# A change to a kernel

A Trainium2 kernel in raw Bass. Each change is traced through the code before it is run; then its result is given, and at the end why.

## The inputs

From the reference program:

~~~python
D_MODEL = 2048
BATCH = 1
SEQ = 256
DEPTH = 1
HEAD_DIM = 128
D_MIX = D_MODEL
N_MIX_HEADS = D_MIX // HEAD_DIM
N_GMLP_GROUPS = N_MIX_HEADS // 4
N_RET_HEADS = (N_MIX_HEADS - N_GMLP_GROUPS) // 2
N_MLA_HEADS = N_MIX_HEADS - N_GMLP_GROUPS - N_RET_HEADS
RET_WIDTH = N_RET_HEADS * HEAD_DIM
MLA_WIDTH = N_MLA_HEADS * HEAD_DIM
GMLP_WIDTH = N_GMLP_GROUPS * HEAD_DIM
Q_LORA_RANK = D_MODEL // 4
KV_LORA_RANK = 512
QK_NOPE_DIM = 128
QK_ROPE_DIM = 64
V_HEAD_DIM = HEAD_DIM
QK_HEAD_DIM = QK_NOPE_DIM + QK_ROPE_DIM
CHUNK = 128
BLOCK_Q = 128
D_FF = ((8 * D_MODEL // 3 + 255) // 256) * 256
ROPE_BASE = 10000.0
EPS = 1e-6
IN_SIZES = [RET_WIDTH, RET_WIDTH, RET_WIDTH, RET_WIDTH,
            Q_LORA_RANK, KV_LORA_RANK, QK_ROPE_DIM,
            GMLP_WIDTH, GMLP_WIDTH]
IN_SPLITS = [int(s) for s in np.cumsum(IN_SIZES)[:-1]]
D_IN = int(sum(IN_SIZES))
kernel_name = "hybrid_retention_mla_gmlp_swiglu"
_drawn_inputs = setup_inputs
def setup_inputs(seed: int = 0) -> dict:
    key = jax.random.key(seed)
    ks = jax.random.split(key, 20)
    f32 = jnp.float32
    def w(k, shape, fan_in):
        return jax.random.normal(k, shape, f32) * (fan_in ** -0.5)
    def gain(k, shape):
        return 1.0 + 0.02 * jax.random.normal(k, shape, f32)
    L = DEPTH
    tri = jnp.tril(jnp.ones((CHUNK, CHUNK), f32))
    w_s = jax.random.normal(ks[10], (L, N_GMLP_GROUPS, CHUNK, CHUNK), f32) * (CHUNK ** -0.5) * tri
    return {
        "x": jax.random.normal(ks[0], (BATCH, SEQ, D_MODEL), f32),
        "positions": jnp.broadcast_to(jnp.arange(SEQ, dtype=jnp.int32), (BATCH, SEQ)),
        "attn_norm": gain(ks[1], (L, D_MODEL)),
        "w_in": w(ks[2], (L, D_MODEL, D_IN), D_MODEL),
        "mla_q_norm": gain(ks[3], (L, Q_LORA_RANK)),
        "w_uq": w(ks[4], (L, Q_LORA_RANK, N_MLA_HEADS * QK_HEAD_DIM), Q_LORA_RANK),
        "mla_kv_norm": gain(ks[5], (L, KV_LORA_RANK)),
        "w_ukv": w(ks[6], (L, KV_LORA_RANK, N_MLA_HEADS * (QK_NOPE_DIM + V_HEAD_DIM)), KV_LORA_RANK),
        "gmlp_v_norm": gain(ks[7], (L, GMLP_WIDTH)),
        "gmlp_w_s": w_s,
        "gmlp_b_s": 1.0 + 0.02 * jax.random.normal(ks[11], (L, N_GMLP_GROUPS, CHUNK), f32),
        "mix_norm": gain(ks[12], (L, D_MIX)),
        "w_out": w(ks[13], (L, D_MIX, D_MODEL), D_MIX),
        "ffn_norm": gain(ks[14], (L, D_MODEL)),
        "w_gate": w(ks[15], (L, D_MODEL, D_FF), D_MODEL),
        "w_up": w(ks[16], (L, D_MODEL, D_FF), D_MODEL),
        "w_down": w(ks[17], (L, D_FF, D_MODEL), D_FF),
        "final_norm": gain(ks[18], (D_MODEL,)),
    }
def setup_inputs(seed=0):
    import zlib
    import numpy as np
    out = dict(_drawn_inputs(seed))
    spreads = {}
    factors = {'mla_q_norm': 6.444,
     'mla_kv_norm': 4.258,
     'gmlp_v_norm': 8.0,
     'gmlp_b_s': 8.0,
     'mix_norm': 4.099,
     'ffn_norm': 4.75,
     'final_norm': 2.828}
    for name, (base, spread) in spreads.items():
        noise = np.random.default_rng([zlib.crc32(name.encode()), seed]).standard_normal(out[name].shape)
        drawn = base * np.exp(spread * noise) if base else spread * noise
        out[name] = __import__('jax').numpy.asarray(drawn.astype(out[name].dtype))
    for name, factor in factors.items():
        out[name] = (out[name] * factor).astype(out[name].dtype)
    return out
~~~

## The kernel

This version passes the check below. Parts that the changes do not touch are left out, as marked.

~~~python
from contextlib import ExitStack
import numpy as np
import concourse.bass as bass
from concourse import mybir
F32 = mybir.dt.float32
F32R = mybir.dt.float32r
I32 = mybir.dt.int32
ACT = mybir.ActivationFunctionType
ALU = mybir.AluOpType
AX = mybir.AxisListType
P = 128
TOK = 2
D = 2048
KT = D // P
COLS = 512
KC = 4
RING = 4
AHEAD = 3
RH, MH, GH = 6, 6, 4
QK = 192
PE_W = 64
D_FF = 5632
FS = D_FF // COLS
HKT = D_FF // P
EPS = 1e-6
G_ATTN, G_Q, G_KV, G_MIX, G_FFN, G_BS, G_ROWS = 0, 16, 20, 24, 40, 56, 60
C0 = 24
UQ0 = 36
UKV0 = 39
G0 = 42
O0 = 50
FF0 = 66
FB = KT // 2
DN0 = FF0 + FS * FB
N_CHUNKS = DN0 + HKT
SUMS = (0, 2, 4)
NS = len(SUMS)
ACT_OUT = 768
C_BASE, GU_BASE, GV_BASE = 3072, 4160, 4672
C_W = [512, 288, 288]
OUT_ORDER = [(0, 0), (1, 0), (0, 1), (1, 1), (0, 2), (1, 2), (0, 3), (1, 3)] + [
    (s, g) for s in (2, 3) for g in range(4)]
READERS = {"rt": "a", "rs": "v", "ro": "a", "cq": "av", "ck": "av", "pt": "a",
           "ms": "v", "ptr": "a", "mo": "a", "gs": "v", "yt": "av", "xt2": "av", "xs2": "a"}
UNITS = {}
X_PIECES = [(0, 2), (2, 4), (4, 8), (8, 12), (12, 16)]
def put(step, *units):
    UNITS.setdefault(step, []).extend(units)
# ... lines 49 to 55 left out
put(38, ("yt", 0))
put(39, ("yt", 1), ("yt", 2))
put(40, ("pt", 0), ("pt", 1))
MS0 = 42
for _s in range(MS0, MS0 + MH + 2):
    for _kind, _lag in (("mo", 2), ("ptr", 1), ("ms", 0)):
        if 0 <= _s - MS0 - _lag < MH:
            put(_s, (_kind, _s - MS0 - _lag))
put(49, ("gs", 0))
put(50, ("gs", 1))
put(51, ("yt", 3), ("yt", 4), ("yt", 5))
put(54, ("yt", 6), ("yt", 7))
for _step, _pairs in ((58, (0, 1)), (59, (2, 3)), (62, (4, 5)), (FF0, (6, 7))):
    put(_step, *(("xs2" if _pair in SUMS else "xt2", _pair) for _pair in _pairs))
XS_SPLIT = {59: 0, 60: 1, 63: 2}
MID = 51
ORDER = [u for s in sorted(UNITS) for u in UNITS[s]]
INDEX = {u: n for n, u in enumerate(ORDER)}
def read_by(engine, n):
    return sum(engine in READERS[u[0]] for u in ORDER[:n + 1])
def build(nc, t):
    with ExitStack() as ctx:
        base = (nc.sbuf_base + 31) // 32 * 32
        def at(name, offset, shape, dt=F32):
            return nc.alloc_sbuf_tensor_at(name, [P, *shape], dt, offset=base + offset)
        def sem(name):
            return ctx.enter_context(nc.semaphore(name))
        K = 1024
        raw = [at(f"raw{i}", 8 * K * i, [KC, COLS]) for i in range(RING)]
        w_lo = [at(f"w_lo{i}", 8 * K * i, [KC, COLS], F32R) for i in range(RING)]
# ... lines 86 to 88 left out
        t_hi = [at(f"t_hi{i}", 80 * K + 8 * K * i, [4, COLS], F32R) for i in range(2)]
        xin = at("xin", 96 * K, [TOK, D])
        xT_hi = at("xT_hi", 112 * K, [KT, 2 * P], F32R)
        xT_lo = at("xT_lo", 128 * K, [KT, 2 * P], F32R)
        xT_raw = at("xT_raw", 128 * K, [KT, 2 * P])
        xp_hi, xp_lo, offset = [], [], 112 * K
        for p in range(FB):
            blocks = [7, P] if p in SUMS else [2, 2 * P]
            size = 4 * blocks[0] * blocks[1]
            xp_hi.append(at(f"xp_hi{p}", offset, blocks, F32R))
            xp_lo.append(at(f"xp_lo{p}", offset + size, blocks, F32R))
            offset += 2 * size
        H0 = 153 * K
        assert offset <= H0
        hid = at("hid", H0, [HKT, 2 * P])
        mix = at("mix", H0 + 44 * K, [4, COLS])
        gate = at("gate", H0 + 52 * K, [TOK, COLS])
        xf = at("xf", H0 + 56 * K, [8, P])
        dx_hi = [at(f"dx_hi{i}", H0 + 56 * K + 2 * K * i, [2 * P], F32R) for i in range(RING)]
        dx_lo = [at(f"dx_lo{i}", H0 + 57 * K + 2 * K * i, [2 * P], F32R) for i in range(RING)]
        yT_hi = at("yT_hi", H0, [KT, 2 * P], F32R)
        yT_lo = at("yT_lo", H0 + 16 * K, [KT, 2 * P], F32R)
        ckT_hi, ckT_lo = at("ckT_hi", H0 + 8 * K, [4, 2 * P], F32R), at("ckT_lo", H0 + 24 * K, [4, 2 * P], F32R)
        cqT_hi, cqT_lo = at("cqT_hi", H0 + 12 * K, [4, 2 * P], F32R), at("cqT_lo", H0 + 28 * K, [4, 2 * P], F32R)
        Z0 = 64 * K
# ... lines 114 to 118 left out
        def qT(h):
            c = 1536 + (h % 3) * 256
            return z_ret[:, h // 3, c:c + 256]
# ... lines 122 to 145 left out
        SG = Z4 + 9 * K + 512
# ... lines 147 to 155 left out
        SM = H0 + 64 * K
# ... lines 157 to 160 left out
        S = at("stats", SM + 1664, [192])
# ... lines 162 to 164 left out
        def stat(n):
            nonlocal st
            st += n
            assert st <= 192
            return S[:, st - n:st]
# ... lines 170 to 173 left out
            def __init__(self, name, n):
                self.ss, self.rms, self.r = stat(n), stat(n), stat(n)
                self.squared = sem(f"{name}_squared")
                self.summed = sem(f"{name}_summed")
                self.rooted = sem(f"{name}_rooted")
                self.ready = sem(f"{name}_rstd")
# ... lines 180 to 183 left out
        ps = ctx.enter_context(nc.psum_tensor("ps", [P, 8, 512], F32))
        bank = [ps[:, i, :] for i in range(8)]
        def unit_bank(u):
            return bank[4 + INDEX[u] % 4]
# ... lines 188 to 191 left out
        chunk_used = sem("chunk_used")
# ... lines 193 to 200 left out
        unit_act, unit_dve = sem("unit_act"), sem("unit_dve")
# ... lines 202 to 207 left out
        ffn_done, gate_set, hid_made = sem("ffn_done"), sem("gate_set"), sem("hid_made")
# ... lines 209 to 223 left out
        ACC_C, ACC_G, ACC_O = 10, 16, 20
        DONE_C, DONE_G, DONE_O = 6, 9, 11
# ... lines 226 to 231 left out
        def width(n):
            if C0 <= n < UQ0:
                return C_W[(n - C0) // 4]
            return 384 if UQ0 <= n < UKV0 else COLS
# ... lines 236 to 238 left out
            def load(n, slot, src):
                sp.wait_ge(chunk_used, n - (RING - 1))
                k, c = src.shape[1], src.shape[2]
                sp.dma_start(raw[slot][:, 0:k, 0:c], src).then_inc(raw_in[slot], 16)
# ... lines 243 to 268 left out
            def load_rows(n, slot, src):
                sp.wait_ge(chunk_used, n - (RING - 1))
                sp.dma_start(raw[slot][:].rearrange("p a b -> p (a b)").unsqueeze(1), src).then_inc(raw_in[slot], 16)
# ... lines 272 to 284 left out
            def then(ins):
                nonlocal step
                step += 1
                ins.then_inc(pool_step, 1)
                pool.wait_ge(pool_step, step)
# ... lines 290 to 320 left out
        def _(act):
            def high(n, k=KC, c=COLS):
                act.wait_ge(raw_in[n % 4], 16 * (n // 4 + 1))
                nc.scalar.activation(w_hi[n % 4][:, 0:k, 0:c], raw[n % 4][:, 0:k, 0:c], ACT.Copy).then_inc(hi_ready, 1)
            def high_at(i, body, n, k=KC):
                act.wait_ge(raw_in[n % 4], i * (4 * body) + 16 * (n // 4 + 1))
                nc.scalar.activation(w_hi[n % 4][:, 0:k, :], raw[n % 4][:, 0:k, :], ACT.Copy).then_inc(hi_ready, 1)
            def unit(u):
                act.wait_ge(unit_filled, INDEX[u] + 1)
                return unit_bank(u)
            def split_hi(u, dst, gain):
                b, kt = unit(u), 2 * u[1]
                for k in (kt, kt + 1):
                    ins = nc.scalar.activation(dst[:, k, :], b[:, (k - kt) * 256:(k - kt + 1) * 256], ACT.Copy,
                                               scale=gcols[:, gain + k:gain + k + 1])
                ins.then_inc(unit_act, 1)
            def root(norm, n, width):
                act.wait_ge(norm.summed, n)
                nc.scalar.activation(norm.rms, norm.ss, ACT.Sqrt, bias=eps, scale=1.0 / width).then_inc(norm.rooted, 1)
            def sum_squares(norm, n, out, in_, accum):
                if n:
                    act.wait_ge(norm.summed, n)
                nc.scalar.activation(out, in_, ACT.Square, accum_out=accum).then_inc(norm.summed, 1)
# ... lines 344 to 346 left out
            def split_x_hi(piece):
                k0, k1 = X_PIECES[piece]
                act.wait_ge(xT_in[k0 // 4], 16)
                for k in range(k0, k1):
                    ins = nc.scalar.activation(xT_hi[:, k, :], xT_raw[:, k, :], ACT.Copy,
                                               scale=gcols[:, G_ATTN + k:G_ATTN + k + 1])
                ins.then_inc(xT_hi_made, 1)
            def high_half(n, half, landed, made):
                act.wait_ge(landed, 16)
                nc.scalar.activation(w_hi[n][:, half:half + 2, :], raw[n][:, half:half + 2, :], ACT.Copy).then_inc(made, 1)
# ... lines 357 to 364 left out
            def evacuate(n, count, dsts, func=ACT.Copy, scale=None, banks=0, out=acc_free):
                act.wait_ge(acc_done, count + 1)
                for b, dst in enumerate(dsts):
                    if b:
                        act.wait_ge(chunk_used, n + 1)
                    nc.scalar.activation(dst, bank[banks + b][:, 0:dst.shape[-1]], func, scale=scale[:, b:b + 1]).then_inc(out, 1)
# ... lines 371 to 478 left out
            def split_pair_hi(u, b):
                pair = u[1]
                for j in range(2):
                    k = 2 * pair + j
                    ins = nc.scalar.activation(xp_hi[pair][:, j, :], b[:, j * 256:(j + 1) * 256], ACT.Copy,
                                               scale=gcols[:, G_FFN + k:G_FFN + k + 1])
                ins.then_inc(unit_act, 1)
            def fill_sums(u, b):
                pair, s = u[1], SUMS.index(u[1])
                if s:
                    act.wait_ge(xs_made, s)
                for j, blocks in ((0, xf[:, 0:2, :]), (1, xf[:, 2:4, :])):
                    k = 2 * pair + j
                    ins = nc.scalar.activation(blocks, b[:, j * 256:(j + 1) * 256].rearrange("p (t c) -> p t c", t=2),
                                               ACT.Copy, scale=gcols[:, G_FFN + k:G_FFN + k + 1])
                    if j == 0:
                        ins.then_inc(xs_filled, 1)
                ins.then_inc(unit_act, 1)
            def prep_hi(i, q):
                slot, p = (FF0 + q) % 4, q % FB
                act.wait_ge(raw_in[slot], i * (4 * FB) + 16 * ((FF0 + q) // 4 + 1))
                if p not in SUMS:
                    nc.scalar.activation(w_hi[slot][:], raw[slot][:], ACT.Copy).then_inc(hi_ready, 1)
                    return
                s, done = SUMS.index(p), SUMS.index(p) + NS * (q // FB)
                nc.scalar.activation(w_hi[slot][:, 1:4, :], raw[slot][:, 1:4, :], ACT.Copy).then_inc(hi_ready, 1)
                act.wait_ge(sum_step, i * (3 * NS) + 3 * (done + 1))
                nc.scalar.activation(t_hi[s % 2][:], t_sum[s % 2][:], ACT.Copy).then_inc(tops_hi, 1)
            x2_step = {55 + 1: 0, 57: 1, 61: 2, 65: 3}
            for n in range(G0, FF0):
# ... lines 509 to 519 left out
                if n in XS_SPLIT:
                    s = XS_SPLIT[n]
                    act.wait_ge(xs_sum, 3 * s + 3)
                    nc.scalar.activation(xp_hi[SUMS[s]][:], xf[:, 1:8, :], ACT.Copy).then_inc(xs_hi, 1)
                for u in UNITS.get(n, []):
                    kind, h = u
# ... lines 526 to 530 left out
                    elif kind == "ptr":
                        nc.scalar.activation(pT[:], unit(u)[:, 0:384], ACT.Copy).then_inc(unit_act, 1)
                    elif kind == "mo":
                        o = unit(u)
                        act.wait_ge(inverted, h + 1)
                        for b in range(TOK):
                            ins = nc.scalar.activation(y_mla[:, b, h * P:(h + 1) * P], o[:, b * P:(b + 1) * P], ACT.Copy,
                                                       scale=rinv[:, 2 * (h % 3) + b:2 * (h % 3) + b + 1])
                        ins.then_inc(unit_act, 1)
                    elif kind == "yt":
                        split_hi(u, yT_hi, G_MIX)
# ... lines 542 to 551 left out
                if n == G0 + 7:
                    act.wait_ge(unit_act, read_by("a", INDEX[("mo", MH - 1)]))
                    nc.scalar.activation(sq_mla, y_mla[:], ACT.Square).then_inc(nmla.squared, 1)
                if n == O0 + 1:
# ... lines 556 to 566 left out
            def keep_hidden(i, k):
                for u in range(2):
                    act.wait_ge(turned, i * 2 + (u - 1))
                    nc.scalar.activation(hid[:, bass.ds(i * 4 + (2 * u - 4), 2), :].rearrange("p a b -> p (a b)"),
                                         bank[3], ACT.Copy).then_inc(hid_kept, 1)
            def down_hi(i, k):
                n = DN0 + k
                act.wait_ge(raw_in[n % 4], i * 16 + 16 * (n // 4 + 1))
                nc.scalar.activation(w_hi[n % 4][:], raw[n % 4][:], ACT.Copy).then_inc(hi_ready, 1)
                act.wait_ge(hid_kept, 2 * FS if k >= HKT - 4 else 2 * FS - 2)
                nc.scalar.activation(dx_hi[k % 4][:], hid[:, bass.ds(i * 4 + k, 1), :].rearrange("p a b -> p (a b)"),
                                     ACT.Copy).then_inc(dx_split, 1)
            def ffn(i, first=False, last=False):
                for p in range(FB):
                    if p == 0 and first:
                        for u in UNITS[FF0]:
                            act.wait_ge(unit_filled, INDEX[u] + 1)
                            split_pair_hi(u, bank[3])
                    elif p == 0:
                        keep_hidden(i, p)
                    if p == 4:
                        act.wait_ge(mix_done, i * 2 + 1)
                        if not first:
                            act.wait_ge(mixed, i * 2)
                        nc.scalar.activation(mix[:, 0, :], bank[4], ACT.Copy).then_inc(mix_first, 1)
                    if p == FB - 1:
                        if first:
                            act.wait_ge(nx2.ready, 1)
                        for b in range(TOK):
                            act.wait_ge(ffn_done, i * 3 + (2 * b + 1))
                            nc.scalar.activation(gate[:, b, :], bank[b], ACT.Silu,
                                                 scale=nx2.r[:, b:b + 1]).then_inc(gate_set, 1)
                    if last and p + AHEAD >= FB:
                        down_hi(0, p + AHEAD - FB)
                    else:
                        prep_hi(i, p + AHEAD)
                    if first and p == 0:
                        root(nx2, 1, D)
            ffn(0, first=True)
            with act.Fori(1, FS - 1) as i:
                ffn(i)
            ffn(FS - 1, last=True)
            for k in range(4):
                if k == 0:
                    keep_hidden(FS, k)
                    act.wait_ge(chunk_used, DN0)
                    act.dma_start(fnorm[:], t["final_norm"].partition_broadcast(P)).then_inc(fnorm_in, 16)
                down_hi(0, k + AHEAD)
# ... lines 615 to 619 left out
            for b in range(TOK):
# ... lines 621 to 631 left out
                cols = xin[:, b, 0:ACT_OUT]
                nc.scalar.activation(cols, cols, ACT.Copy, scale=nx3.r[:, b:b + 1]).then_inc(scaled_act, 1)
                act.wait_ge(scaled_act, b + 1)
                act.dma_start(out_v[:, b, 0:ACT_OUT], cols).then_inc(out_done, 16)
        @block.vector
        def _(dve):
            step = 0
            def then(ins):
                nonlocal step
                step += 1
                ins.then_inc(dve_step, 1)
                dve.wait_ge(dve_step, step)
            def low(n, k=KC, c=COLS):
                dve.wait_ge(hi_ready, n + 1)
                nc.vector.tensor_tensor(w_lo[n % 4][:, 0:k, 0:c], raw[n % 4][:, 0:k, 0:c],
                                        w_hi[n % 4][:, 0:k, 0:c].bitcast(F32), ALU.subtract).then_inc(lo_ready, 1)
            def low_at(i, body, n, k=KC):
                dve.wait_ge(hi_ready, i * body + (n + 1))
                nc.vector.tensor_tensor(w_lo[n % 4][:, 0:k, :], raw[n % 4][:, 0:k, :],
                                        w_hi[n % 4][:, 0:k, :].bitcast(F32), ALU.subtract).then_inc(lo_ready, 1)
            def filled(u):
                dve.wait_ge(unit_filled, INDEX[u] + 1)
                return unit_bank(u)
            def split_lo(u, dst, hi, gain):
                b, kt = filled(u), 2 * u[1]
                dve.wait_ge(unit_act, read_by("a", INDEX[u]))
                for k in (kt, kt + 1):
                    ins = nc.vector.scalar_tensor_tensor(
                        out=dst[:, k, :], in0=b[:, (k - kt) * 256:(k - kt + 1) * 256],
                        scalar=gcols[:, gain + k:gain + k + 1], in1=hi[:, k, :].bitcast(F32),
                        op0=ALU.mult, op1=ALU.subtract)
                ins.then_inc(unit_dve, 1)
            def sum_heads(norm, squares_of, heads):
                dve.wait_ge(norm.squared, 1)
                nc.vector.tensor_reduce(norm.ss.rearrange("p (t h) -> p t h", t=TOK),
                                        squares_of.rearrange("p t (h d) -> p t h d", h=heads),
                                        AX.X, ALU.add).then_inc(norm.summed, 1)
            def invert(norm):
                dve.wait_ge(norm.rooted, 1)
                nc.vector.reciprocal(norm.r, norm.rms).then_inc(norm.ready, 1)
                dve.wait_ge(norm.ready, 1)
            def scale_heads(norm, y, heads):
                v = y.rearrange("p t (h d) -> p t h d", h=heads)
                r = norm.r.rearrange("p (t h) -> p t h", t=TOK).unsqueeze(3).to_broadcast([P, TOK, heads, P])
                return nc.vector.tensor_tensor(v, v, r, ALU.mult)
            nc.vector.memset(warm[:], 0.0).then_inc(warm_set, 1)
            nc.vector.memset(eps, EPS).then_inc(eps_set, 1)
            def split_x_lo(piece):
                k0, k1 = X_PIECES[piece]
                dve.wait_ge(xT_hi_made, piece + 1)
                for k in range(k0, k1):
                    ins = nc.vector.scalar_tensor_tensor(
                        out=xT_lo[:, k, :], in0=xT_raw[:, k, :], scalar=gcols[:, G_ATTN + k:G_ATTN + k + 1],
                        in1=xT_hi[:, k, :].bitcast(F32), op0=ALU.mult, op1=ALU.subtract)
                ins.then_inc(xT_made, 1)
            def low_half(n, half, hi, made):
                dve.wait_ge(hi, n + 1)
                nc.vector.tensor_tensor(w_lo[n][:, half:half + 2, :], raw[n][:, half:half + 2, :],
                                        w_hi[n][:, half:half + 2, :].bitcast(F32), ALU.subtract).then_inc(made, 1)
# ... lines 691 to 775 left out
            def split_pair_lo(u, b):
                pair = u[1]
                dve.wait_ge(unit_act, read_by("a", INDEX[u]))
                for j in range(2):
                    k = 2 * pair + j
                    ins = nc.vector.scalar_tensor_tensor(
                        out=xp_lo[pair][:, j, :], in0=b[:, j * 256:(j + 1) * 256],
                        scalar=gcols[:, G_FFN + k:G_FFN + k + 1], in1=xp_hi[pair][:, j, :].bitcast(F32),
                        op0=ALU.mult, op1=ALU.subtract)
                ins.then_inc(unit_dve, 1)
            def add_sums(u):
                s = SUMS.index(u[1])
                dve.wait_ge(unit_act, read_by("a", INDEX[u]))
                a21, a11, a12, a22 = (xf[:, j, :] for j in range(4))
                s1, n2, s3, s4 = (xf[:, j, :] for j in range(4, 8))
                nc.vector.tensor_tensor(s1, a22, a21, ALU.subtract).then_inc(xs_sum, 1)
                nc.vector.tensor_tensor(s3, a11, a21, ALU.subtract)
                dve.wait_ge(xs_sum, 3 * s + 1)
                nc.vector.tensor_tensor(n2, s1, a11, ALU.add).then_inc(xs_sum, 1)
                dve.wait_ge(xs_sum, 3 * s + 2)
                nc.vector.tensor_tensor(s4, a12, n2, ALU.subtract).then_inc(xs_sum, 1)
            def split_sums(s):
                dve.wait_ge(xs_hi, s + 1)
                nc.vector.tensor_tensor(xp_lo[SUMS[s]][:], xf[:, 1:8, :], xp_hi[SUMS[s]][:].bitcast(F32),
                                        ALU.subtract).then_inc(xs_made, 1)
            def prep_lo(i, q):
                n, slot, p = FF0 + q, (FF0 + q) % 4, q % FB
                if p not in SUMS:
                    dve.wait_ge(hi_ready, i * FB + (n + 1))
                    nc.vector.tensor_tensor(w_lo[slot][:], raw[slot][:], w_hi[slot][:].bitcast(F32),
                                            ALU.subtract).then_inc(lo_ready, 1)
                    return
                s, done = SUMS.index(p) % 2, SUMS.index(p) + NS * (q // FB)
                t1, t3, t2, t4 = (t_sum[s][:, j, :] for j in range(4))
                b12, b22, b21 = raw[slot][:, 0, :], raw[slot][:, 2, :], raw[slot][:, 3, :]
                dve.wait_ge(raw_in[slot], i * (4 * FB) + 16 * (n // 4 + 1))
                nc.vector.tensor_tensor(t_sum[s][:, 0:2, :], raw[slot][:, 1:3, :],
                                        b12.unsqueeze(1).to_broadcast([P, 2, COLS]), ALU.add).then_inc(sum_step, 1)
                dve.wait_ge(sum_step, i * (3 * NS) + (3 * done + 1))
                nc.vector.tensor_tensor(t2, t1, b22, ALU.add).then_inc(sum_step, 1)
                dve.wait_ge(sum_step, i * (3 * NS) + (3 * done + 2))
                nc.vector.tensor_tensor(t4, t2, b21, ALU.add).then_inc(sum_step, 1)
                dve.wait_ge(sum_step, i * (3 * NS) + (3 * done + 3))
                dve.wait_ge(hi_ready, i * FB + (n + 1))
                nc.vector.tensor_tensor(w_lo[slot][:, 1:4, :], raw[slot][:, 1:4, :], w_hi[slot][:, 1:4, :].bitcast(F32),
                                        ALU.subtract)
                dve.wait_ge(tops_hi, i * NS + (done + 1))
                nc.vector.tensor_tensor(t_lo[s][:], t_sum[s][:], t_hi[s][:].bitcast(F32),
                                        ALU.subtract).then_inc(lo_ready, 1)
            out_step = {56: 0, 57: 1, 61: 2, 65: 3}
            for n in range(G0, FF0):
                if n in out_step:
                    s = out_step[n]
                    dve.wait_ge(acc_done, DONE_O + s + 1)
                    for b in range(TOK):
                        if b:
                            dve.wait_ge(chunk_used, n + 1)
                        cols = xin[:, b, s * COLS:(s + 1) * COLS]
                        nc.vector.tensor_tensor(cols, bank[2 * (s % 2) + b][:], cols, ALU.add).then_inc(acc_free, 1)
                if n == O0:
                    invert(nmla)
# ... lines 837 to 847 left out
                for u in UNITS.get(n, []):
                    kind, h = u
                    if kind == "ms":
# ... lines 851 to 854 left out
                        ins = nc.vector.tensor_tensor(probs[:, P:3 * P].rearrange("p (a c) -> p a c", a=2),
                                                      b[:, P:3 * P].rearrange("p (a c) -> p a c", a=2),
                                                      causal[:].unsqueeze(1).to_broadcast([P, 2, P]), ALU.add)
                        ins.then_inc(unit_dve, 1)
                        dve.wait_ge(unit_dve, read_by("v", INDEX[u]))
                        nc.vector.tensor_reduce(smax[:, 1:2], probs[:, 0:256], AX.X, ALU.max)
                        then(nc.vector.tensor_reduce(smax[:, 0:1], probs[:, 256:384], AX.X, ALU.max))
                        nc.vector.tensor_scalar(nmax, smax, -(QK ** -0.5), None, ALU.mult).then_inc(masked, 1)
                    elif kind == "gs":
# ... lines 864 to 866 left out
                        for j in range(2):
                            g = 2 * h + j
                            cols = z_gu[:, :, g * P:(g + 1) * P]
                            nc.vector.scalar_tensor_tensor(
                                out=cols, in0=b[:, j * 256:(j + 1) * 256].rearrange("p (t c) -> p t c", t=TOK),
                                scalar=gcols[:, G_BS + g:G_BS + g + 1], in1=cols, op0=ALU.add, op1=ALU.mult).then_inc(gm_sum, 1)
                        dve.wait_ge(gm_sum, 2 * h + 2)
                        dve.sem_inc(unit_dve, 1)
# ... lines 875 to 898 left out
            def mix_sums(i):
                u3_u4, v = mix[:, 1:3, :], mix[:, 3, :]
                dve.wait_ge(mix_first, i + 1)
                dve.wait_ge(mix_done, i * 2 + 2)
                nc.vector.tensor_tensor(v, mix[:, 0, :], bank[5], ALU.subtract).then_inc(mix_step, 1)
                dve.wait_ge(mix_step, i * 3 + 1)
                nc.vector.tensor_tensor(u3_u4, ps[:, 6:8, :], v.unsqueeze(1).to_broadcast([P, 2, COLS]),
                                        ALU.add).then_inc(mix_step, 1)
                dve.wait_ge(mix_step, i * 3 + 2)
                nc.vector.tensor_tensor(v, bank[7], mix[:, 1, :], ALU.add).then_inc(mix_step, 1)
            def mix_banks(i):
                for half, op in ((0, ALU.add), (1, ALU.subtract)):
                    if half == 0:
                        dve.wait_ge(part_done, i + 1)
                    else:
                        dve.wait_ge(chunk_used, i * FB + (FF0 + 6))
                        dve.wait_ge(mix_step, i * 3 + 3)
                    banks = ps[:, 2 * half:2 * half + 2, :]
                    nc.vector.tensor_tensor(banks, banks, mix[:, 2 * half:2 * half + 2, :], op).then_inc(mixed, 1)
            def down_lo(i, k):
                n = DN0 + k
                dve.wait_ge(hi_ready, i * 4 + (n + 1))
                nc.vector.tensor_tensor(w_lo[n % 4][:], raw[n % 4][:], w_hi[n % 4][:].bitcast(F32),
                                        ALU.subtract).then_inc(lo_ready, 1)
                dve.wait_ge(dx_split, i * 4 + (k + 1))
                nc.vector.tensor_tensor(dx_lo[k % 4][:], hid[:, bass.ds(i * 4 + k, 1), :].rearrange("p a b -> p (a b)"),
                                        dx_hi[k % 4][:].bitcast(F32), ALU.subtract).then_inc(dx_made, 1)
            def ffn(i, first=False, last=False):
                for p in range(FB):
                    if p == 0 and first:
                        for u in UNITS[FF0]:
                            dve.wait_ge(unit_filled, INDEX[u] + 1)
                            split_pair_lo(u, bank[3])
                    if p == 4:
                        mix_sums(i)
                    if p == 5:
                        mix_banks(i)
                    if p == FB - 1:
                        for b in range(TOK):
                            dve.wait_ge(gate_set, i * 2 + (b + 1))
                            if b == 0:
                                dve.wait_ge(ffn_done, i * 3 + 2)
                            else:
                                dve.wait_ge(chunk_used, i * FB + (FF0 + FB))
                            nc.vector.scalar_tensor_tensor(out=gate[:, b, :], in0=bank[2 + b],
                                                           scalar=nx2.r[:, b:b + 1], in1=gate[:, b, :],
                                                           op0=ALU.mult, op1=ALU.mult).then_inc(hid_made, 1)
                    if last and p + AHEAD >= FB:
                        down_lo(0, p + AHEAD - FB)
                    else:
                        prep_lo(i, p + AHEAD)
                    if first and p == 0:
                        dve.wait_ge(nx2.squared, 8)
                        nc.vector.tensor_reduce(nx2.ss, ss_x2.rearrange("p (t s) -> p t s", t=TOK), AX.X,
# ... lines 953 to 958 left out
            def add_residual(b):
                for c in range(4):
                    if b + c < 4:
                        dve.wait_ge(res_done, 4 * b + c + 1)
                    else:
                        dve.wait_ge(chunk_used, DN0 + 4)
                    out = bank[4 - 4 * b + c]
                    nc.vector.tensor_tensor(out, out, xin[:, b, c * COLS:(c + 1) * COLS], ALU.add).then_inc(res_added, 1)
# ... lines 967 to 976 left out
            for b in range(TOK):
                for c in range(4):
# ... lines 979 to 982 left out
                    cols = slice(c * COLS, (c + 1) * COLS)
                    nc.vector.tensor_tensor(xin[:, b, cols], bank[4 - 4 * b + c], fnorm[:, cols], ALU.mult).then_inc(gained, 1)
                dve.wait_ge(nx3.rooted, b + 1)
                nc.vector.reciprocal(nx3.r[:, b:b + 1], nx3.rms[:, b:b + 1]).then_inc(nx3.ready, 1)
                dve.wait_ge(nx3.ready, b + 1)
                dve.wait_ge(gained, 4 * b + 4)
                cols = xin[:, b, ACT_OUT:D]
                nc.vector.tensor_scalar(cols, cols, nx3.r[:, b:b + 1], None, ALU.mult).then_inc(scaled_dve, 1)
        @block.tensor
        def _(pe_):
            def product(out, hi, lo, w_h, w_l, start, stop):
                nc.tensor.matmul(out, hi, w_h, start=start, stop=False)
                nc.tensor.matmul(out, hi, w_l, start=False, stop=False)
                return nc.tensor.matmul(out, lo, w_h, start=False, stop=stop)
            def rows(n, b, src_hi, src_lo, kts, banks, start, stop, width=COLS, first=0):
                cols = slice(b * P, (b + 1) * P)
                for j, k in enumerate(kts):
                    mm = product(bank[banks + b][:, 0:width], src_hi[:, k, cols], src_lo[:, k, cols],
                                 w_hi[n % 4][:, first + j, 0:width], w_lo[n % 4][:, first + j, 0:width],
                                 start and j == 0, stop and j == len(kts) - 1)
                return mm
            def chunk(n, src_hi, src_lo, kts, banks, start, stop, width=COLS, free=None, i=0, body=0, done=None):
                pe_.wait_ge(lo_ready, i * body + (n + 1))
                for b in range(TOK):
                    if start and free is not None:
                        pe_.wait_ge(free[0], free[1] + b)
                    mm = rows(n, b, src_hi, src_lo, kts, banks, start, stop, width)
                    if b == 0 and stop:
                        mm.then_inc(done or acc_done, 1)
                    if b == 0 and n == MID:
                        run_units(n)
                mm.then_inc(chunk_used, 1)
            def begin(u):
                prev = INDEX[u] - 4
                if prev >= 0:
                    for engine, counter in (("a", unit_act), ("v", unit_dve)):
                        if read_by(engine, prev):
                            pe_.wait_ge(counter, read_by(engine, prev))
                return unit_bank(u)
            def after(counter, engine, u):
                pe_.wait_ge(counter, read_by(engine, INDEX[u]))
            def turn(out, in_):
                return nc.tensor.transpose(out, in_, ident[:])
            def turn_tiles(b, src, kt):
                for k in range(2):
                    for tb in range(TOK):
                        mm = turn(b[:, k * 256 + tb * P:k * 256 + (tb + 1) * P], src[:, tb, (kt + k) * P:(kt + k + 1) * P])
                return mm
# ... lines 1031 to 1102 left out
            def turn_x2(b, u):
                if u[0] == "xt2":
                    return turn_tiles(b, xin, 2 * u[1])
                for j, (k, tb) in enumerate(((0, 1), (0, 0), (1, 0), (1, 1))):
                    kt = 2 * u[1] + k
                    mm = turn(b[:, j * P:(j + 1) * P], xin[:, tb, kt * P:(kt + 1) * P])
                return mm
            def run_units(step):
                for u in UNITS.get(step, []):
                    run_unit(u)
            def keep_warm(count):
                for _ in range(count):
                    nc.tensor.matmul(bank[4][:], warm[:, 0:P], warm[:], start=True, stop=True)
            pe_.wait_ge(warm_set, 1)
            keep_warm(24)
            for n in range(2):
                for half, made in ((0, half_lo), (2, lo_ready)):
                    pe_.wait_ge(xT_made, (1, 2, 3, 3)[2 * n + half // 2])
                    pe_.wait_ge(made, n + 1)
                    for b in range(TOK):
                        mm = rows(n, b, xT_hi, xT_lo, range(4 * n + half, 4 * n + half + 2), 2, n + half == 0, False,
                                  first=half)
                mm.then_inc(chunk_used, 1)
            for n in range(2, 4):
                pe_.wait_ge(xT_made, n + 2)
# ... lines 1128 to 1140 left out
            for n in range(UQ0, G0):
# ... lines 1142 to 1162 left out
                for b in range(TOK):
                    toks = slice(b * P, (b + 1) * P)
                    for k in range(4):
                        parts = [m[:, k, 0:2 * head_w].rearrange("p (h c) -> p h c", h=2)[:, :, off:off + rest] for m in (hi, lo)]
                        mm = product(bank[b0 + 1][:, b * 2 * rest:(b + 1) * 2 * rest], s_hi[:, k, toks], s_lo[:, k, toks],
                                     parts[0], parts[1], k == 0, k == 3)
                mm.then_inc(chunk_used, 1)
                run_units(n)
            for n in range(G0, O0):
# ... lines 1172 to 1176 left out
            for n in range(O0, FF0):
# ... lines 1178 to 1181 left out
                if n != MID:
                    run_units(n)
            def group(out, x_hi, x_lo, w_h, w_l, start, stop, resumed=False):
                n = 3 * len(x_hi)
                for j in range(len(x_hi)):
                    for m, (x, wt) in enumerate(((x_hi[j], w_h[j]), (x_hi[j], w_l[j]), (x_lo[j], w_h[j]))):
                        mm = nc.tensor.matmul(out, x, wt, start=start and j + m == 0, stop=stop and 3 * j + m == n - 1,
                                              skip_group_check=resumed)
                return mm
            def hidden_turn(i, u):
                if u == 0:
                    pe_.wait_ge(hid_made, i * 2)
                else:
                    pe_.wait_ge(hid_kept, i * 2 - 1)
                turn_tiles(bank[3], gate, 2 * u).then_inc(turned, 1)
            def late_unit(j):
                u = UNITS[FF0][j]
                if j == 0:
                    pe_.wait_ge(acc_free, ACC_O + 8)
                else:
                    pe_.wait_ge(unit_dve, read_by("v", INDEX[UNITS[FF0][0]]))
                turn_x2(bank[3], u).then_inc(unit_filled, 1)
            def sums_chunk(i, p, first):
                slot, s = (FF0 + p) % 4, SUMS.index(p)
                start, stop = s == 0, s == NS - 1
                bare = {"b11": 1, "b22": 2, "b21": 3}
                tops = {"t1": 0, "t3": 1, "t2": 2, "t4": 3}
                if first:
                    pe_.wait_ge(xs_made, s + 1)
                if start:
                    if first:
                        after(unit_act, "a", ("xt2", 5))
                        after(unit_dve, "v", ("xt2", 5))
                    else:
                        pe_.wait_ge(mix_step, i * 3)
                for out, x, right in ((4, 0, "b11"), (5, 4, "t2"), (7, 3, "t1"), (6, 5, "t3"),
                                      (0, 1, "b21"), (2, 6, "b22"), (1, 2, "t4")):
                    if start and out < 3:
                        if first:
                            pe_.wait_ge(acc_free, ACC_O + 5 + out)
                        elif out == 2:
                            pe_.wait_ge(hid_made, i * 2 - 1)
                        else:
                            pe_.wait_ge(gate_set, i * 2 - (1 if out == 0 else 0))
                    if right in bare:
                        j, hi, lo = bare[right], w_hi[slot], w_lo[slot]
                    else:
                        j, hi, lo = tops[right], t_hi[s % 2], t_lo[s % 2]
                    mm = group(bank[out], [xp_hi[p][:, x, :]], [xp_lo[p][:, x, :]], [hi[:, j, :]], [lo[:, j, :]],
                               start, stop and out >= 4)
                    if stop and out in (4, 6):
                        mm.then_inc(mix_done, 1)
                mm.then_inc(chunk_used, 1)
            def plain_chunk(i, p, first):
                slot = (FF0 + p) % 4
                if first:
                    after(unit_dve, "v", ("xt2", p))
                sides = ((0, 0), (1, 0), (0, 1), (1, 1)) if p in (5, 6) else ((0, 0), (0, 1), (1, 0), (1, 1))
                for g, (b, up) in enumerate(sides):
                    if p == 1 and g == 1:
                        late_unit(1) if first else hidden_turn(i, 1)
                    if p == 1 and g == 3:
                        if first:
                            after(unit_dve, "v", UNITS[FF0][1])
                        else:
                            pe_.wait_ge(hid_kept, i * 2)
                    if p == 6 and g % 2 == 0:
                        pe_.wait_ge(mixed, i * 2 + (g // 2 + 1))
                    toks = slice(b * P, (b + 1) * P)
                    cols = (1, 3) if not up else (0, 2)
                    mm = group(bank[2 * up + b], [xp_hi[p][:, j, toks] for j in range(2)],
                               [xp_lo[p][:, j, toks] for j in range(2)], [w_hi[slot][:, j, :] for j in cols],
                               [w_lo[slot][:, j, :] for j in cols], p == 1 and g == 3, p in (5, FB - 1), resumed=p > 5)
                    if p == 5 and g == 1:
                        mm.then_inc(part_done, 1)
                    if p == FB - 1 and g < 3:
                        mm.then_inc(ffn_done, 1)
                mm.then_inc(chunk_used, 1)
            def ffn(i, first=False):
                for p in range(FB):
                    pe_.wait_ge(lo_ready, i * FB + (FF0 + p + 1))
                    if p in SUMS:
                        sums_chunk(i, p, first)
                    else:
                        plain_chunk(i, p, first)
                    if p == 0:
                        late_unit(0) if first else hidden_turn(i, 0)
            ffn(0, first=True)
            with pe_.Fori(1, FS) as i:
                ffn(i)
            def down_group(k, b, c, start=False, stop=False, resumed=True):
                slot, toks = (DN0 + k) % 4, slice(b * P, (b + 1) * P)
                return group(bank[4 - 4 * b + c], [dx_hi[k % 4][:, toks]], [dx_lo[k % 4][:, toks]],
                             [w_hi[slot][:, c, :]], [w_lo[slot][:, c, :]], start, stop, resumed)
            def down_ready(i, k):
                pe_.wait_ge(lo_ready, i * 4 + (DN0 + k + 1))
                pe_.wait_ge(dx_made, i * 4 + (k + 1))
# ... lines 1279 to 1290 left out
            for k in range(2):
                down_group(k, 1, 3, start=k == 0, resumed=False).then_inc(chunk_used, 1)
            for k in range(2, 4):
                down_ready(0, k)
                for b in range(TOK):
                    for c in range(4):
# ... lines 1297 to 1299 left out
                        if k == b + 2 and b + c < 4:
                            mm.then_inc(res_done, 1)
                mm.then_inc(chunk_used, 1)
            with pe_.Fori(1, HKT // 4 - 1) as i:
                for k in range(4):
                    down_ready(i, k)
                    for b in range(TOK):
                        for c in range(4):
                            if k == 0 and b == 1:
                                pe_.wait_ge(res_added, 4 + c + 1)
                            mm = down_group(k, b, c)
                    mm.then_inc(chunk_used, 1)
            early = range(HKT - 4, HKT - 1)
            for k in early:
# ... lines 1314 to 1339 left out
def gate_up_blocks(gate, up):
    halves = [np.asarray(m)[0].reshape(FB, 2, P, FS, COLS) for m in (up, gate)]
    return np.stack(halves, 4).transpose(3, 0, 2, 1, 4, 5).reshape(FS * FB * P, 4 * COLS)
_INS = ["x", "positions", "w_in", "w_uq", "w_ukv", "gmlp_v_norm", "w_out", "w_down", "final_norm"]
_GAINS = ["attn_norm", "mla_q_norm", "mla_kv_norm", "mix_norm", "ffn_norm", "gmlp_b_s"]
def kernel(**inputs):
# ... lines 1346 to 1356 left out
    for name, a in [(n, inputs[n]) for n in _INS] + list(laid.items()) + list(consts().items()):
        a = np.ascontiguousarray(a)
        arrays[f"in_{name}"] = a
        t[name] = nc.dram_tensor(f"in_{name}", a.shape, mybir.dt.from_np(a.dtype), kind="ExternalInput").ap()
    t["out"] = nc.dram_tensor("out_0", (1, TOK * P, D), F32, kind="ExternalOutput").ap()
# ... lines 1362 to 1365 left out
~~~

## The check

Each version is built for the chip and then run in the instruction-level simulator with its race detector on. The run must end, and the outputs must be finite and agree with the reference within bounds. A version can fail by a data race, a semaphore race, a deadlock, NaN or inf, wrong values, a read of memory that it has not written, or a refusal by the build. The simulator fills memory that was never written with NaN and refuses most reads of bytes that still belong to an earlier tile. The race detector takes semaphore waits and drains, with what follows from them, as order. Queue order serves between TensorE's matmuls and transposes, except in the row-tile case below; on another engine it does not order a compute instruction's write after an earlier compute instruction's read, whatever the distance. It also counts as data races, when nothing orders them, two engines on one PSUM bank and 32-partition quadrant, reads included; two matmuls from different row tiles of one tiling mode into one bank and quadrant; and two Pool instructions in which different Q7 cores both read or both write the same 16 partitions, the cores being counted from each operand's start partition. A wait on an engine's compute instruction covers its earlier compute instructions. Most reads of SBUF or PSUM bytes last written under another tensor's name are refused, padding included.

## Change 1, to the kernel above

~~~diff
--- before.py
+++ after.py
@@ -33,7 +33,7 @@
 FB = KT // 2
 DN0 = FF0 + FS * FB
 N_CHUNKS = DN0 + HKT
-SUMS = (0, 2, 4)
+SUMS = (0, 2, 4, 5)
 NS = len(SUMS)
 ACT_OUT = 768
 C_BASE, GU_BASE, GV_BASE = 3072, 4160, 4672
@@ -65,9 +65,9 @@
 put(50, ("gs", 1))
 put(51, ("yt", 3), ("yt", 4), ("yt", 5))
 put(54, ("yt", 6), ("yt", 7))
-for _step, _pairs in ((58, (0, 1)), (59, (2, 3)), (62, (4, 5)), (FF0, (6, 7))):
+for _step, _pairs in ((58, (0, 1)), (59, (2, 3)), (62, (4,)), (63, (5,)), (FF0, (6, 7))):
     put(_step, *(("xs2" if _pair in SUMS else "xt2", _pair) for _pair in _pairs))
-XS_SPLIT = {59: 0, 60: 1, 63: 2}
+XS_SPLIT = {59: 0, 60: 1, 63: 2, 64: 3}
 MID = 51
 ORDER = [u for s in sorted(UNITS) for u in UNITS[s]]
 INDEX = {u: n for n, u in enumerate(ORDER)}
@@ -98,7 +98,7 @@
             xp_hi.append(at(f"xp_hi{p}", offset, blocks, F32R))
             xp_lo.append(at(f"xp_lo{p}", offset + size, blocks, F32R))
             offset += 2 * size
-        H0 = 153 * K
+        H0 = 156 * K
         assert offset <= H0
         hid = at("hid", H0, [HKT, 2 * P])
         mix = at("mix", H0 + 44 * K, [4, COLS])
@@ -584,7 +584,7 @@
                             split_pair_hi(u, bank[3])
                     elif p == 0:
                         keep_hidden(i, p)
-                    if p == 4:
+                    if p == SUMS[-1]:
                         act.wait_ge(mix_done, i * 2 + 1)
                         if not first:
                             act.wait_ge(mixed, i * 2)
@@ -593,7 +593,7 @@
                         if first:
                             act.wait_ge(nx2.ready, 1)
                         for b in range(TOK):
-                            act.wait_ge(ffn_done, i * 3 + (2 * b + 1))
+                            act.wait_ge(ffn_done, i * 3 + (b + 1))
                             nc.scalar.activation(gate[:, b, :], bank[b], ACT.Silu,
                                                  scale=nx2.r[:, b:b + 1]).then_inc(gate_set, 1)
                     if last and p + AHEAD >= FB:
@@ -809,6 +809,8 @@
                 t1, t3, t2, t4 = (t_sum[s][:, j, :] for j in range(4))
                 b12, b22, b21 = raw[slot][:, 0, :], raw[slot][:, 2, :], raw[slot][:, 3, :]
                 dve.wait_ge(raw_in[slot], i * (4 * FB) + 16 * (n // 4 + 1))
+                if p == SUMS[-1]:
+                    dve.wait_ge(chunk_used, i * FB + (FF0 + SUMS[1] + 1))
                 nc.vector.tensor_tensor(t_sum[s][:, 0:2, :], raw[slot][:, 1:3, :],
                                         b12.unsqueeze(1).to_broadcast([P, 2, COLS]), ALU.add).then_inc(sum_step, 1)
                 dve.wait_ge(sum_step, i * (3 * NS) + (3 * done + 1))
@@ -911,7 +913,7 @@
                     if half == 0:
                         dve.wait_ge(part_done, i + 1)
                     else:
-                        dve.wait_ge(chunk_used, i * FB + (FF0 + 6))
+                        dve.wait_ge(chunk_used, i * FB + (FF0 + 7))
                         dve.wait_ge(mix_step, i * 3 + 3)
                     banks = ps[:, 2 * half:2 * half + 2, :]
                     nc.vector.tensor_tensor(banks, banks, mix[:, 2 * half:2 * half + 2, :], op).then_inc(mixed, 1)
@@ -929,15 +931,15 @@
                         for u in UNITS[FF0]:
                             dve.wait_ge(unit_filled, INDEX[u] + 1)
                             split_pair_lo(u, bank[3])
-                    if p == 4:
+                    if p == SUMS[-1]:
                         mix_sums(i)
-                    if p == 5:
+                    if p == SUMS[-1] + 1:
                         mix_banks(i)
                     if p == FB - 1:
                         for b in range(TOK):
                             dve.wait_ge(gate_set, i * 2 + (b + 1))
                             if b == 0:
-                                dve.wait_ge(ffn_done, i * 3 + 2)
+                                dve.wait_ge(ffn_done, i * 3 + 3)
                             else:
                                 dve.wait_ge(chunk_used, i * FB + (FF0 + FB))
                             nc.vector.scalar_tensor_tensor(out=gate[:, b, :], in0=bank[2 + b],
@@ -1210,8 +1212,8 @@
                     pe_.wait_ge(xs_made, s + 1)
                 if start:
                     if first:
-                        after(unit_act, "a", ("xt2", 5))
-                        after(unit_dve, "v", ("xt2", 5))
+                        after(unit_act, "a", ("xs2", 5))
+                        after(unit_dve, "v", ("xt2", 3))
                     else:
                         pe_.wait_ge(mix_step, i * 3)
                 for out, x, right in ((4, 0, "b11"), (5, 4, "t2"), (7, 3, "t1"), (6, 5, "t3"),
@@ -1236,7 +1238,7 @@
                 slot = (FF0 + p) % 4
                 if first:
                     after(unit_dve, "v", ("xt2", p))
-                sides = ((0, 0), (1, 0), (0, 1), (1, 1)) if p in (5, 6) else ((0, 0), (0, 1), (1, 0), (1, 1))
+                sides = ((0, 0), (1, 0), (0, 1), (1, 1)) if p > SUMS[-1] else ((0, 0), (0, 1), (1, 0), (1, 1))
                 for g, (b, up) in enumerate(sides):
                     if p == 1 and g == 1:
                         late_unit(1) if first else hidden_turn(i, 1)
@@ -1245,14 +1247,14 @@
                             after(unit_dve, "v", UNITS[FF0][1])
                         else:
                             pe_.wait_ge(hid_kept, i * 2)
-                    if p == 6 and g % 2 == 0:
+                    if p == SUMS[-1] + 2 and g % 2 == 0:
                         pe_.wait_ge(mixed, i * 2 + (g // 2 + 1))
                     toks = slice(b * P, (b + 1) * P)
                     cols = (1, 3) if not up else (0, 2)
                     mm = group(bank[2 * up + b], [xp_hi[p][:, j, toks] for j in range(2)],
                                [xp_lo[p][:, j, toks] for j in range(2)], [w_hi[slot][:, j, :] for j in cols],
-                               [w_lo[slot][:, j, :] for j in cols], p == 1 and g == 3, p in (5, FB - 1), resumed=p > 5)
-                    if p == 5 and g == 1:
+                               [w_lo[slot][:, j, :] for j in cols], p == 1 and g == 3, p > SUMS[-1], resumed=p == SUMS[-1] + 2)
+                    if p == SUMS[-1] + 1 and g == 1:
                         mm.then_inc(part_done, 1)
                     if p == FB - 1 and g < 3:
                         mm.then_inc(ffn_done, 1)
~~~

### Trace

1. Hunks in order.
- `SUMS` gains pair 5; `NS` becomes 4.
- Unit `xs2 4` stays at step 62, `xs2 5` moves to 63; `XS_SPLIT` gains `64: 3`. Touches `xf`, `xp_hi[5]`, `xp_lo[5]`, banks 4 to 7.
- `H0` goes from 153K to 156K.
- ACT `ffn`: the `mix` copy of bank 4 moves to p = 5; the `ffn_done` threshold changes.
- `prep_lo`: a wait on `chunk_used` before `t_sum`.
- `mix_banks`: `chunk_used` threshold +1.
- DVE `ffn`: `mix_sums` at 5, `mix_banks` at 6, `ffn_done` +3.
- `sums_chunk`: first-trip waits renamed.
- `plain_chunk`: side order, `mixed`, stop, `resumed` and `part_done` shifted by one chunk.

2. Space below `H0`. A sums pair takes 2 × 4·7·128 = 7168 bytes, a plain pair 2 × 2048 = 4096. Four of each give 28672 + 16384 = 45056 = 44K, and 112K + 44K = 156K. `assert offset <= H0` holds with equality.

3. Space at the top. `SM = H0 + 64 * K` = 225280; `S` ends at SM + 1664 + 768 = 227712. The Trainium skill's SBUF page gives 224 KiB = 229376 active bytes per partition, so 1664 remain for `nc.sbuf_base`. The page also counts about 208 KiB as usable after descriptor scratch, yet the passing version already reached 224640 = 219.4K plus base, so that reserve is not what binds here. The value of `sbuf_base`, and whether lines 162 to 164 allocate above `S`, are not printed. The visible sum fits; some risk stays.

4. Do the moved `xp` pieces land on live bytes? Pair 5 now covers 141K to 148K and is written at step 64. `xT` (112K to 144K) feeds the input projection only, and the last `yt` units run at step 54. Some left-out allocations may lie in this range; the bytes up to 153K were already taken by pairs 6 and 7 at `FF0`. Nothing printed conflicts.

5. The single `xf` for s = 3. ACT at n = 63 first splits s = 2 (`xs_sum` 9, from DVE's unit at 62), then `fill_sums` waits `xs_made` ≥ 3. DVE makes that in `split_sums(2)`; its call site is left out, presumably driven by `XS_SPLIT`. Steps 58, 59, 60 have the same shape: fill 0, split 0 and fill 1, split 1. `add_sums` writes `xf[:, 4:8]` after `unit_act`, which ACT raised after its `xs_made` wait, so DVE's earlier read is ordered too. At 64, ACT waits `xs_sum` 12, the third increment of s = 3.

6. Does unit 5 have its data? It reads kt 10 and 11, columns 1280 to 1535, inside s = 2, which DVE adds at n = 61. The wait inside `run_unit` is left out; the transpose reads the same columns as before, and later.

7. First-trip waits of `sums_chunk`. The last four units on banks 4 to 7 are xs2 2, xt2 3, xs2 4, xs2 5. `after(unit_act, "a", ("xs2", 5))` covers every ACT read. Kind `xs2` has no "v", so `("xt2", 3)` is the last DVE reader. Plain chunks are 1, 3, 6, 7, whose `xt2` names exist; late units 6 and 7 use bank 3.

8. `t_sum`, `t_hi`, `t_lo` slots: p = 0, 2, 4, 5 use 0, 1, 0, 1. Can q = 5 overwrite slot 1 while chunk 2 reads it? Chunk FF0+5 is loaded after `chunk_used` FF0+2, which covers chunks 0 and 1 only. The added wait is FF0+2+1 = FF0+3, so chunk 2 is done. ACT's `t_hi` write follows through `sum_step`. For q = 4, the load needs FF0+1, so chunk 0 is done. For q = 8 it needs FF0+5, so chunk 4 is done; for q = 10 FF0+7, so chunk 5 is done. All reuses are ordered.

9. Does the new wait hang? DVE prepares q = 5 at p = 2, having prepared 2, 3 and 4. Chunk 2 needs `lo_ready` FF0+3, plus chunk 1's `hid_kept` 2i, which ACT gives at p = 0, or on the first trip the late units, which both engines serve at p = 0. PE reaches chunk 2 without DVE's p = 2 work.

10. Counts. `sum_step` is 3·NS = 12 per trip: q = 5 waits i·12 + 10, 11, 12. q = 8 has done = 4 and waits 13 to 15, and at trip i + 1 the index continues. `tops_hi` uses NS = 4 alike. In the last trip q stops at 7, so no sums of a missing trip are requested.

11. Mixing. At p = 5, `stop` closes banks 4, 5, 7, 6; `mix_done` rises after 4 and after 6. ACT at p = 5 waits 2i+1 and copies bank 4 while PE is on other banks; `mixed` ≥ 2i frees `mix`. `mix_sums` waits 2i+2, when PE is on banks 0, 2, 1. It also waits `mix_first`, so the next trip's `mix_step` 3i wait covers ACT's read of bank 4 as well.

12. Chunk 6 runs banks 0, 1, 2, 3 in that order because p > 5. `part_done` comes at g = 1, with banks 0 and 1 finished; DVE adds there while PE writes 2 and 3. Half 1 waits FF0+7, so chunk 6 is whole. Chunk 7 waits `mixed` 2i+1 before bank 0 and 2i+2 before bank 2. No bank is shared at once.

13. Accumulation. Chunk 6 stops banks 0 to 3; chunk 7 has start False, `resumed` True. By the PSUM page of the Trainium skill VectorE writes leave the written bits alone, so chunk 7 adds onto the mixed values. Bank 3 starts at p = 1, g = 3 and takes no sums products, as before.

14. Chunk 7 signals banks 0, 1, 2 as `ffn_done` 3i+1, 3i+2, 3i+3. ACT waits b+1: bank 0, then bank 1. DVE waits 3i+3 for bank 2 and `chunk_used` FF0+8 for bank 3. All four thresholds match the new order. Next-trip starts (`gate_set` 2i−1 for bank 0, `hid_made` 2i−1 for bank 2, `gate_set` 2i for bank 1) still name the last readers.

15. Cycle search around p = 5 to 7. ACT's copy needs chunk 5, prepared at p = 2. DVE's `mix_banks` at p = 6 needs chunk 6, prepared at p = 3. `prep_hi(8)` follows the copy and needs DVE's sums, which follow `mix_sums`, which needs only that copy. ACT at p = 7 needs chunk 7, prepared at p = 4, and `mixed`. The chain advances.

16. Weighing. The riskiest new access is DVE's write of `t_sum[1]` for q = 5, and it is closed by `dve.wait_ge(chunk_used, i * FB + (FF0 + SUMS[1] + 1))`. Residual doubt lies with the top of SBUF and the left-out lines. The forecast is a pass.

Verdict before the run: it passes the check (chance of passing: 80 in 100).

### Result

The version passed the check. It also gave the right result on a Trainium2 chip.

## Why change 1 passed

A near version deadlocked:

~~~text
DeadlockException: Deadlock detected!
simulate(): machine quiescent with 21 timeline(s) still parked — deadlock:
  core 0 I-1687: parked on SemWait { wait: SyncWait { sync_type: semaphore, id: 166, ant_name: Some("unit_act"), wait_mode: sem_ge_imm, wait_value: Some(44), wait_reg: None }, receive_overhead_ns: 7 }
  core 0 I-4121: parked on SemWait { wait: SyncWait { sync_type: semaphore, id: 146, ant_name: Some("lo_ready"), wait_mode: sem_ge_imm, wait_value: Some(67), wait_reg: None }, receive_overhead_ns: 12 }
[cut]
~~~

From that version to this one:

~~~diff
--- before.py
+++ after.py
@@ -66,5 +66,5 @@
 put(51, ("yt", 3), ("yt", 4), ("yt", 5))
 put(54, ("yt", 6), ("yt", 7))
-for _step, _pairs in ((58, (0, 1)), (59, (2, 3)), (62, (4, 5)), (FF0, (6, 7))):
+for _step, _pairs in ((58, (0, 1)), (59, (2, 3)), (62, (4,)), (63, (5,)), (FF0, (6, 7))):
     put(_step, *(("xs2" if _pair in SUMS else "xt2", _pair) for _pair in _pairs))
 XS_SPLIT = {59: 0, 60: 1, 63: 2, 64: 3}
~~~

The place most open to failure is the single `xf` shared by all four sums pairs. `fill_sums` for s = 3 waits `act.wait_ge(xs_made, s)`, that is 3. The third `xs_made` comes from `split_sums(2)`, which waits `xs_hi` 3, and ACT raises that itself in the `XS_SPLIT` block at n = 63, printed ahead of the units of the same step.

With `(62, (4,)), (63, (5,))` ACT fills pair 4 at 62, splits s = 2 at 63 and only then fills pair 5.

The near version kept `(62, (4, 5))`. There ACT meets the wait for `xs_made` 3 at n = 62, before its own split at 63, so it waits on an increment that depends on its later instruction. Nothing else can supply it.

The message agrees. `lo_ready` 67 is FF0 + 1, the first feed-forward chunk, which PE awaits. `unit_act` 44 is likely DVE in `add_sums` for `("xs2", 5)`; the message names no engine, and the numbering of early units is left out.

The rule is in the code: on one in-order engine, the instruction that leads to an increment must precede the wait for it.

The trace in hindsight. The forecast was right. Step 5 decided it: it placed ACT's split of s = 2 at 63 before the `xs_made` ≥ 3 wait of `fill_sums`, which is the order the near version lacked. It did not say that placing both pairs at 62 would hang. One clause of step 15 is too narrow: `mix_sums` needs not only ACT's copy but also `mix_done` 2i+2, which PE raises in chunk 5 without waiting for that copy, so the step's conclusion holds. Step 5 rested on the left-out call of `split_sums`, and step 6 on the left-out wait in `run_unit`. The result settles step 3's doubt: SBUF suffices, with 1664 bytes above the visible sum before `nc.sbuf_base`. It also settles step 4's doubt about left-out allocations in this range.

To carry over. When another unit is added to a pipeline over one shared buffer, check on each engine that the step which frees the buffer is issued before the step that waits for it to be free, and move the unit's step along with the release table.
